# A change to a kernel

A Trainium2 kernel in raw Bass. Each change is traced through the code before it is run; then its result is given, and at the end why.

## The inputs

From the reference program:

~~~python
D_MODEL = 1024
BATCH = 1
SEQ = 512
DEPTH = 2
GRID_W = 64
CTX_LEN = 256
HEAD_DIM = 64
GROUP_W = D_MODEL // 4
N_HEADS = GROUP_W // HEAD_DIM
N_KV_HEADS = N_HEADS // 2
GQ = N_HEADS // N_KV_HEADS
KV_W = N_KV_HEADS * HEAD_DIM
IN_W = 5 * GROUP_W + 2 * (GROUP_W + 2 * KV_W)
SHORT_CONV = 3
CONF_CONV = 31
WINDOW = 128
Q_BLOCK = 128
N_EXPERTS = 16
EXPERT_FF = D_MODEL
CAPACITY_FACTOR = 2
ROPE_THETA = 10000.0
EPS = 1e-6
DEPTH_2 = 1
ROPE_THETA_2 = 500000.0
D_FF = 2816
MLA_HEADS = 8
MLA_Q_RANK = 256
MLA_KV_RANK = 128
MLA_NOPE = 64
MLA_ROPE = 32
MLA_V = 64
MLA_WIDTH = MLA_HEADS * MLA_V
DIFF_HEADS = 4
DIFF_HEAD_DIM = 64
DIFF_ROT = DIFF_HEAD_DIM // 4
DIFF_WIDTH = DIFF_HEADS * 2 * DIFF_HEAD_DIM
IN_SPLITS = (MLA_Q_RANK, MLA_KV_RANK, MLA_ROPE, DIFF_WIDTH, DIFF_WIDTH, DIFF_WIDTH, D_MODEL, D_MODEL)
IN_COLS = sum(IN_SPLITS)
_first_inputs = second_inputs
_narrow_inputs = second_inputs
_drawn_inputs = setup_inputs
def setup_inputs(seed=0):
    out = dict(first_inputs(seed))
    for name, value in second_inputs(seed + 1).items():
        if name != "x":
            out[name + "_2"] = value
    return out
def setup_inputs(seed=0):
    import zlib
    import numpy as np
    out = dict(_drawn_inputs(seed))
    spreads = {}
    factors = {'sink': 8.0,
     'q_norm_g': 8.0,
     'k_norm_g': 8.0,
     'diff_lam_q2_2': 7.208,
     'diff_lam_k2_2': 7.208}
    for name, (base, spread) in spreads.items():
        noise = np.random.default_rng([zlib.crc32(name.encode()), seed]).standard_normal(out[name].shape)
        drawn = base * np.exp(spread * noise) if base else spread * noise
        out[name] = __import__('jax').numpy.asarray(drawn.astype(out[name].dtype))
    for name, factor in factors.items():
        out[name] = (out[name] * factor).astype(out[name].dtype)
    return out
~~~

## The kernel

This version passes the check below. Parts that the changes do not touch are left out, as marked.

~~~python
import itertools
from contextlib import ExitStack
import numpy as np
import concourse.bass as bass
from concourse import mybir
F32 = mybir.dt.float32
U32 = mybir.dt.uint32
I32 = mybir.dt.int32
F32R = mybir.dt.float32r
BF16 = mybir.dt.bfloat16
ALU = mybir.AluOpType
ACT = mybir.ActivationFunctionType
AX = mybir.AxisListType
P = 128
D = 1024
KD = D // P
SEQ = 512
CTX = 256
ST = SEQ // P
CT = CTX // P
NTOK = SEQ + CTX
LAYERS = 2
HD = 64
# ... lines 24 to 26 left out
EXPERTS = 16
CAP_X = 2 * SEQ // EXPERTS
CAP_C = 2 * CTX // EXPERTS
# ... lines 30 to 63 left out
ADA_BANK = 7
# ... lines 65 to 68 left out
HALF_LANE, C_LANE = 32, 64
# ... lines 70 to 82 left out
    def at(self, signal, n):
        return self.base.get(signal, 0) + n
# ... lines 85 to 162 left out
        self.eng, self.sem, self.n, self.turns = eng, sem, 0, 0
# ... lines 164 to 177 left out
def block_one_stages(a):
# ... lines 179 to 185 left out
    for l in range(LAYERS):
# ... lines 187 to 196 left out
        parts = 2 if l == 0 else 1
# ... lines 198 to 201 left out
        for lo, hi in spans:
            g = (hi // P) * parts - 1
            units.append((weight_unit(a["w_in"][l], (lo, hi)), (g % banks, g // banks)))
        units.append((None, ((groups - 1) % banks, (groups - 1) // banks)))
        stages.append(Stage("conv_in", l, bank_uses=[(groups - b + banks - 1) // banks for b in range(banks)] + ([CT] * 2 if l else []),
                            units=units, parts=parts, banks=banks,
                            signals=dict(dict(tables_loaded=16 * 5, angles=1, sines=1, lam_sum=1, lam_exp=1, mean_root=CT, h_ready=CT,
                                                      spread=CT, spread_taken=CT) if l else {}, in_modulated=0 if l else KD * parts,
                                         in_high=KD * parts, in_low0=KD // 2 * parts, in_low1=KD // 2 * parts,
# ... lines 211 to 218 left out
        stages.append(Stage(
            "attend", l, groups=groups,
            signals=dict(rowmax_full=units, rowmax_free=units, neg_max=len(groups), shift_full=len(groups), shift_done=len(groups),
# ... lines 222 to 224 left out
                         prob_read=events - sum(len(group.steps[-1].parts) for group in groups if group.kind == 1), mixed=2 * len(groups), mixed_taken=4 * len(groups))))
# ... lines 226 to 235 left out
        both = tiles > ST
        own = {name: EXPERTS for name in ("x_full", "x_done", "silu_x", "act_x", "act_done", "y_x")}
        if both:
            own.update({name: EXPERTS for name in ("c_full", "c_done", "silu_ctx", "act_c", "y_high", "y_c")})
        own.update({f"piece{i}": 16 * EXPERTS for i in range(8)})
        own.update({f"piece{i}": 8 * EXPERTS for i in range(8, PIECES)})
        own["gates_loaded"] = 64 if both else 32
# ... lines 243 to 249 stand in the diff
                            signals=dict(own, tokens_loaded=16,
                                         gu_read=4 * EXPERTS, d_read=4 * EXPERTS)))
    return stages
def block_two_stages(a):
    def unit(source, rows, cols):
        (r0, r1), (c0, c1) = rows, cols
        k = (r1 - r0) // P
        def load(slot):
            out = slot[:, 0:k * (c1 - c0)].rearrange("p (k n) -> p k n", k=k)
            return out, source[r0:r1, c0:c1].rearrange("(k p) n -> p k n", p=P)
# ... lines 260 to 280 left out
    for half in range(2):
# ... lines 282 to 319 left out
class PlanTwo:
# ... lines 321 to 325 left out
        self.turned = [self.use(6 if p < PROJECT_STEPS or p % 2 else 1) for p in range(n)]
        self.sums = [self.use(7 if g < PROJECT_STEPS // 2 or g % 2 else 2) for g in range(n // 2)]
# ... lines 328 to 338 left out
        rows = sorted(((2 * self.first_pair[self.units[2 * g][1]] + 12, 1, g) if self.units[2 * g][0] else (2 * g + 4, 0, g))
                      for g in range(n // 2))
# ... lines 341 to 355 left out
    def finished_tile(self, step):
        return self.first_pair.index(step // 2) if step >= 0 and step % 2 == 0 and step // 2 in self.first_pair else None
    def probs_on_act(self, p):
        return self.units[p][0] == 1 and self.units[p][3] == 0
def two_blocks_kernel(nc, a, out, stages):
    with ExitStack() as ctx:
        def sb(name, shape, dtype=F32):
            return ctx.enter_context(nc.sbuf_tensor(name, shape, dtype))
# ... lines 364 to 367 left out
        sem = Semaphores()
        mods_rows = [nc.dram_tensor(f"mods_rows{l}", [2, 6 * D], F32).ap() for l in range(LAYERS)]
        h_rows = [nc.dram_tensor(f"h_rows{l}", [NTOK, D], F32).ap() for l in range(LAYERS)]
        moe_rows = nc.dram_tensor("moe_rows", [NTOK, D], F32).ap()
        bank = ctx.enter_context(nc.psum_tensor("bank", [P, BANKS, BANK], F32))
        slots_at = (nc.sbuf_base + 31) // 32 * 32
        slots = sb("slots", [P, SLOTS, SLOT])
        X_at = (nc.sbuf_base + 31) // 32 * 32
        X = sb("X", [P, ST + CT, D])
        HT_at = (nc.sbuf_base + 31) // 32 * 32
        HT = sb("HT", [P, KD, NTOK])
        ident = sb("ident", [P, P])
        band_at = (nc.sbuf_base + 31) // 32 * 32
        band = sb("band", [P, 2, P])
        mean_at = (nc.sbuf_base + 31) // 32 * 32
        mean_of = sb("mean_of", [P, P])
        rope_at = (nc.sbuf_base + 31) // 32 * 32
        rope_cos = sb("rope_cos", [P, ST, HD])
        rope_sin = sb("rope_sin", [P, ST, HD])
        head_gain = sb("head_gain", [P, LAYERS, 6, HD])
        conv_a_w = sb("conv_a_w", [P, LAYERS, 2, TAPS_A])
        conv_b_w = sb("conv_b_w", [P, LAYERS, 2, TAPS_B])
        conv_vec = sb("conv_vec", [P, 3, LAYERS, 2])
        sink = sb("sink", [P, LAYERS, HEADS])
        router = sb("router", [P, LAYERS, KD, EXPERTS])
        silu_c = sb("silu_c", [P, KD, 32])
        eps = sb("eps", [P, 1])
# ... lines 395 to 401 stand in the diff
        gain_row = nc.alloc_sbuf_tensor_at("gain_row", [P, D], F32, offset=rope_at)
        qk_diff = gain_row[:, :]
        diff_turn_a = nc.alloc_sbuf_tensor_at("diff_turn_a", [P, 2 * D_W // HD * D_ROT // 2], F32, offset=rope_at + 4 * D)
        arena_at = (nc.sbuf_base + 31) // 32 * 32
        arena = sb("arena", [P, 20736])
# ... lines 407 to 409 left out
        at = [0]
        def carve_rounded(name, *shape):
            first = at[0]
            at[0] += int(np.prod(shape))
            assert at[0] <= arena.shape[1], at[0]
            return rounded(name, arena_at, first, *shape)
        def carve(*shape):
            n = int(np.prod(shape))
            v = arena[:, at[0]:at[0] + n]
            at[0] += n
            assert at[0] <= arena.shape[1], at[0]
            if len(shape) == 2:
                return v.rearrange("p (a b) -> p a b", a=shape[0])
            if len(shape) == 3:
                return v.rearrange("p (a b c) -> p a b c", a=shape[0], b=shape[1])
            return v
        PAD_A, PAD_B = TAPS_A // 2, TAPS_B // 2
# ... lines 427 to 433 left out
        h_ring = arena[:, at[0] - 4 * D - (ST + CT) * 2 * P - 2 * NTOK:at[0] - 2 * D].rearrange("p (a b) -> p a b", b=D)
        tail_rows = arena[:, at[0] - 4 * D:at[0]].rearrange("p (a b) -> p a b", b=D)
        join_rows = arena[:, at[0] - 7 * D:at[0] - D].rearrange("p (a b) -> p a b", b=D)
        join_gains = arena[:, 0:2 * D].rearrange("p (a b) -> p a b", b=D)
        assert at[0] - 7 * D >= 2 * LEN_A + 2 * LEN_B
        at_probs = at[0]
        out_mods = arena[:, at_probs:at_probs + 6 * D].rearrange("p (a b) -> p a b", a=6)
# ... lines 441 to 444 left out
        flat_QKT = arena[:, at_moe:at_moe + 4 * NTOK + (ST + CT) * 640 + 192]
# ... lines 446 to 448 left out
        flat_probs = arena[:, at_probs:at_probs + 4 * NTOK]
# ... lines 450 to 467 left out
        ada_pieces = arena[:, at_probs:at_probs + 4 * HALF_SLOT].rearrange("p (a b) -> p a b", a=4)
        after_pieces = arena[:, at_probs + 4 * HALF_SLOT:]
        ada_rows = after_pieces[:, 0:THIRDS * 512].rearrange("p (a b) -> p a b", a=THIRDS)
        assert at_probs + 4 * HALF_SLOT + THIRDS * 512 + 512 <= arena.shape[1]
# ... lines 472 to 478 left out
        u_sq = sig
        u_rstd = mod.rearrange("p a b -> p (a b)")[:, 0:NTOK]
        NS = CAP_X + CAP_C
# ... lines 482 to 489 stand in the diff
        gate_x, act_x = [gate_0, xs_c[:, 0, :]], [act_0, xs_c[:, 1, :]]
        more_pieces = arena[:, at_probs - 2 * HALF_SLOT:at_probs].rearrange("p (a b) -> p a b", a=2)
        assert 2 * LEN_A + 2 * LEN_B + 6 * 512 <= at_probs - 2 * HALF_SLOT
        at[0] = at_probs
        down_pieces = carve(4, HALF_SLOT)
        aff = carve(ST + CT, EXPERTS)
        aff_lanes = carve(2, C_LANE + 32)
        affT, top = carve(HALF), carve(CAP_X)
        places = carve(CAP_X).bitcast(U32)
# ... lines 499 to 505 stand in the diff
        flat_X = X[:, :, :].rearrange("p t n -> p (t n)")
        last_x, last_c = now[:, 12:13], now[:, 13:14]
        token_ids = [conv_a_in[:, 0, PAD_A:PAD_A + SEQ], arena[:, 2 * D:2 * D + SEQ]]
        spread_x = conv_a_in[:, 1, PAD_A:PAD_A + SEQ]
        marks = [flat_HT[:, 2816:2816 + SEQ], arena[:, 2 * D + SEQ:2 * D + 2 * SEQ]]
        token_of_x = gate_of_c
        spread_c = conv_b_in[:, 0, PAD_B:PAD_B + CTX]
        assert 2 * D + 2 * SEQ <= 2 * LEN_A + 2 * LEN_B
        moe_gate_x, moe_gate_c = flat_HT[:, 2304:2816], flat_HT[:, 2816:3328]
# ... lines 515 to 517 left out
        at[0] = 0
# ... lines 519 to 527 left out
        at[0] = at_y
# ... lines 529 to 532 left out
        diff_turn_b = arena[:, 20480:20480 + 2 * D_W // HD * D_ROT // 2]
        assert at_y + KD * SEQ == 20480 and 2 * D_W <= D
        at[0] = 0
# ... lines 536 to 547 left out
        at[0] = 0
# ... lines 549 to 658 left out
        def tile_cols(t):
            return slice(t * P, t * P + P)
        block = ctx.enter_context(nc.Block())
        @block.sync
        def _(sp):
# ... lines 664 to 679 left out
            for stage in stages:
# ... lines 681 to 704 left out
                def load_piece(expert, i):
                    source = (a["w_gate"], a["w_up"])[i % 2][l] if i < 8 else a["w_down"][l]
                    q = i // 2 if i < 8 else i % 4
                    if isinstance(expert, int):
                        source = source[expert]
                    else:
                        source = source[bass.ds(expert, 1), :, :].rearrange("a d f -> (a d) f")
# ... lines 712 to 750 left out
        def _(pe):
# ... lines 752 to 791 left out
            def last_sums(st, t, b):
                experts_of = [other for other in stages if other.name == "experts"][0]
                if t == 0:
                    pe.wait_ge(sem["spread_ready"], experts_of.at("spread_ready", 1))
                    pe.wait_ge(sem["y_x"], experts_of.at("y_x", EXPERTS))
                if t == ST - 1:
# ... lines 798 to 808 stand in the diff
                    last_sums(st, t, 2 * t)
                pe.wait_ge(sem["spread_taken"], st.at("spread_taken", ST))
                for t in range(ST):
                    pe.wait_ge(sem["h_ready"], st.at("h_ready", t + 1))
# ... lines 813 to 830 left out
            def sums_and_last(st, t):
                of = stages[st.number - 1]
                if t == 0:
                    pe.wait_ge(sem["spread_ready"], of.at("spread_ready", EXPERTS))
                    pe.wait_ge(sem["y_x"], of.at("y_x", EXPERTS))
                pe.wait_ge(sem["spread_taken"], of.at("spread_taken", ST * (EXPERTS - 2) + t + 1))
                for h in range(2):
                    rows = slice(64 * h, 64 * h + 64)
                    pe.matmul(bank[:, 2 * t + h, :], ident[:, :], X[:, t, 512 * h:512 * h + 512], start=True, stop=False)
                    mm = pe.matmul(bank[:, 2 * t + h, :], marks[(EXPERTS - 1) % 2][rows, tile_cols(t)], y_x[rows, (EXPERTS - 1) % 2, :],
# ... lines 841 to 857 left out
            def conv_in(st):
                banks = st.facts["banks"]
                parts = st.facts["parts"]
# ... lines 861 to 888 left out
            def qkv(st):
                def turned(i):
# ... lines 891 to 913 left out
            def attend(st):
                groups = st.facts["groups"]
                q_ext = Q_ext(st.layer)
                def row_scores(unit):
# ... lines 918 to 947 left out
                    pe.matmul(bank[:, b + 1, 0:CTX], q, kT[:, SEQ:NTOK], start=True, stop=True).then_inc(sem["rowmax_full"], 1)
# ... lines 949 to 1045 left out
            def conv_out(st):
                parts = [(0, SEQ)] + ([(SEQ, NTOK)] if st.layer == 0 else [])
                out_stage = stage_behind(st)
                def mean(n, source):
                    pe_may_fill(pe, st, 6, n)
                    for q, (lo, hi) in enumerate(parts):
                        product(bank[:, 6 + q, 0:hi - lo], [(mean_of[:, :], s[:, lo:hi]) for s in source],
                                sem["full6"] if q == len(parts) - 1 else None)
# ... lines 1054 to 1101 left out
            def route(st):
                both = st.facts["tiles"] > ST
                lanes = C_LANE + EXPERTS if both else HALF_LANE + EXPERTS
# ... lines 1105 to 1111 left out
                turned = [(n, pair_at[0:EXPERTS, n, :]) for n in ((0, 1, 2, 3) if both else (0, 1, 2))]
# ... lines 1113 to 1116 left out
            def experts(st):
                both = st.facts["both"]
                def turn_rows(half, count):
                    pe.wait_ge(sem[f"gathered{half}"], count)
# ... lines 1121 to 1178 left out
                def spread_tiles(e, first):
                    for t in (first, first + 1):
                        n = ST * e + t
                        if t == 0:
                            pe.wait_ge(sem["spread_ready"], st.at("spread_ready", e + 1))
                            pe.wait_ge(sem["y_x"], st.at("y_x", e + 1))
# ... lines 1185 to 1236 left out
            def ffn_up(st):
                for c in range(F_CHUNKS):
                    b = 2 * (c % 4)
                    for n in range(2):
# ... lines 1241 to 1244 left out
                        up_columns(st, c, n, slice(0, SEQ), sem[f"full{b + n}"])
            def ffn_down(st):
                def add(k, t, half):
# ... lines 1248 to 1278 left out
            def latent_in(st):
# ... lines 1280 to 1282 left out
                def turned(i):
# ... lines 1284 to 1314 left out
            def latent_qk(st):
                out_stage, latent_stage = stage_behind(st), stages[st.number - 1]
                first_parts = PlanTwo().projections(0)
                def turned(i):
# ... lines 1319 to 1346 left out
            def attend_two(st):
# ... lines 1348 to 1382 left out
                def turn(what, i, use):
                    if what == "y":
                        pe.wait_ge(sem["y_rows"], st.at("y_rows", plan.rows_done[i]))
# ... lines 1386 to 1405 left out
            def merge(st):
                for c in range(KD):
                    b, cols = 4 * (c % 2), tile_cols(c % 4)
                    for n, (m, source, ks) in enumerate(((1, 0, range(KD)), (0, 1, range(KD // 2)),
# ... lines 1410 to 1415 left out
                        for k in ks:
                            if c == 0:
                                pe.wait_ge(sem["rows_split"], st.at("rows_split", KD * source + k + 1))
# ... lines 1419 to 1454 left out
        def _(act):
# ... lines 1456 to 1474 left out
            def ada(st):
# ... lines 1476 to 1486 left out
                own = stage_behind(st)
                for c in range(IN_RING[0]):
                    high_columns(own, c)
                for n in range(2 * KD):
                    k, (lo, hi) = in_part(n)
                    act.wait_ge(sem["in_modulated"], own.at("in_modulated", n + 1))
                    act.activation(in_hT_high[0][:, k, lo:hi], HT[:, k, lo:hi], ACT.Copy).then_inc(sem["in_high"], 1)
            def join(st):
                own = stage_behind(st)
# ... lines 1496 to 1530 left out
            def conv_in(st):
                banks = st.facts["banks"]
                parts = st.facts["parts"]
# ... lines 1534 to 1553 left out
            def qkv(st):
# ... lines 1555 to 1560 left out
                def take_turned(i):
                    keys_only = st.layer == 1 and i >= ST
                    q_ext = Q_ext(st.layer)
                    for kind in range(2):
                        b = 6 + kind
                        act.wait_ge(sem[f"full{b}"], at_bank(st, b, i))
                        turned = bank[:, b, 0:3 * P].rearrange("p (k n) -> p k n", n=P)
# ... lines 1568 to 1594 left out
            def attend(st):
# ... lines 1596 to 1615 left out
                def take_outcome(group):
# ... lines 1617 to 1620 left out
                    for j in range(2):
                        y, sums = slice(HD * j, HD * j + HD), slice(HD * (1 - j), HD * (1 - j) + HD)
                        act.wait_ge(sem["mixed"], st.at("mixed", 2 * group.number + 1 + j))
                        act.activation(total[y, 0:n], bank[sums, 6 + j, 0:n], ACT.Copy).then_inc(sem["mixed_taken"], 1)
# ... lines 1625 to 1733 left out
            def experts(st):
# ... lines 1735 to 1747 left out
                def outcome(e):
                    act.wait_ge(sem["d_read"], st.at("d_read", 4) + e * 4)
                    if not (isinstance(e, int) and e == 0):
                        act.wait_ge(sem["y_c"], st.at("y_c", 0) + e)
                    act.activation(y_high[0:64, :], bank[64:P, 6, :], ACT.Copy).then_inc(sem["y_high"], 1)
# ... lines 1753 to 1881 left out
            def attend_two(st):
# ... lines 1883 to 1886 left out
                def exponentials(p):
# ... lines 1888 to 1890 left out
                    if p >= 3:
                        turned, done = plan.turned[p - 3]
                        act.wait_ge(sem[f"full{turned}"], at_bank(st, turned, done))
# ... lines 1894 to 1940 left out
            def merge(st):
                def rows(source, x):
                    for k in range(KD):
                        act.activation(mergeT_high[source][:, k, :], x[:, k, 0:SEQ], ACT.Copy).then_inc(sem["rows_high"], 1)
# ... lines 1945 to 1974 left out
        def _(dve):
# ... lines 1976 to 1983 left out
            def take_third(n):
# ... lines 1985 to 1993 left out
                dve.tensor_tensor(v, bank[:, ADA_BANK, :], ada_bias[:, third, :], ALU.add).then_inc(sem["ada_taken"], 1)
# ... lines 1995 to 2000 left out
                dve.scalar_tensor_tensor(v, v, 1.0, norm_gain[lo:lo + 64, :], ALU.add, ALU.mult).then_inc(sem["mods_rows"], 1)
            def take_mods(l):
                dve.wait_ge(sem["mods_turned"], l + 1)
                turned = bank[:, ADA_BANK, :].rearrange("p (c j r) -> p c j r", c=4, j=4)
# ... lines 2005 to 2024 left out
            def ada(st):
# ... lines 2026 to 2039 left out
                own = stage_behind(st)
# ... lines 2041 to 2053 left out
            def add_last(st, t, b, n):
# ... lines 2055 to 2057 left out
                dve.tensor_tensor(X[:, t, :], X[:, t, :], flat_bank[:, b * BANK:b * BANK + D], ALU.add).then_inc(sem["spread_taken"], 1)
            def join(st):
                own = stage_behind(st)
# ... lines 2061 to 2108 left out
            def conv_in(st):
                banks = st.facts["banks"]
                parts = st.facts["parts"]
# ... lines 2112 to 2150 left out
            def qkv(st):
# ... lines 2152 to 2154 left out
                for i in range(ST + CT):
# ... lines 2156 to 2164 left out
                    dve.tensor_reduce(small[:, h0:6], sq, AX.X, ALU.add).then_inc(sem["head_sums"], 1)
# ... lines 2166 to 2169 left out
                    if i < ST:
                        all_heads = z_tok[:, i % 2, :].rearrange("p (h d) -> p h d", d=HD)
                        swap = z_tok[:, i % 2, :].rearrange("p (h b d) -> p h b d", b=2, d=HD // 4)
                        turned = rope_b.rearrange("p (h b d) -> p h b d", b=2, d=HD // 4)
# ... lines 2174 to 2292 left out
            def w_out(st):
# ... lines 2294 to 2301 left out
                for i in range(tiles):
# ... lines 2303 to 2310 left out
                    dve.tensor_tensor(X[:, i, :], X[:, i, :], h, ALU.add).then_inc(sem["residual"], 1)
# ... lines 2312 to 2316 left out
                    dve.tensor_tensor(h, h, out_mods[:, row + 2, :], ALU.add).then_inc(sem["rows_ready"], 1)
                take_turned(tiles - 1)
            def route(st):
                tiles = st.facts["tiles"]
                both, spans = tiles > ST, tiles // 2
                lanes = C_LANE + EXPERTS if both else HALF_LANE + EXPERTS
# ... lines 2323 to 2330 left out
                step(dve.tensor_reduce(small[:, 8:8 + tiles], v, AX.X, ALU.add))
# ... lines 2332 to 2337 left out
                dve.tensor_copy(affT[0:lanes, :], bank[0:lanes, 1, 0:HALF]).then_inc(sem["free1"], 1)
                dve.wait_ge(sem["free1"], at_bank(st, 1, 0))
                rounds = CAP_X // 8
                for r in range(rounds):
                    ranked = slice(0, lanes if 8 * r < CAP_C else HALF_LANE + EXPERTS)
                    cols, values = slice(8 * r, 8 * r + 8), affT[ranked, :]
# ... lines 2344 to 2347 left out
                first, second, context = slice(0, EXPERTS), slice(HALF_LANE, HALF_LANE + EXPERTS), slice(C_LANE, C_LANE + EXPERTS)
                def again(v, count):
                    return v.unsqueeze(1).broadcast_to([EXPERTS, count, v.shape[-1]])
                at_x = slot_at[first, :]
                step.later(dve.tensor_copy(second_top[first, :], top[second, ::-1]))
                step.later(dve.tensor_scalar(at_x, places[second, ::-1], float(HALF), None, ALU.add))
                step.later(dve.tensor_copy(first_at[first, :], places[first, :]))
                if both:
                    dve.tensor_copy(pair_at[first, 3, :].rearrange("p (a n) -> p a n", a=4), again(places[context, 0:CAP_C], 4))
                    dve.tensor_copy(pair_gate[first, 1, :].rearrange("p (a n) -> p a n", a=4), again(top[context, 0:CAP_C], 4))
# ... lines 2358 to 2362 left out
                step(dve.copy_predicated(at_x, in_first[first, :].bitcast(U32), first_at[first, :]))
                dve.tensor_copy(pair_at[first, 2, :].rearrange("p (a n) -> p a n", a=2), again(at_x, 2))
                for n in range(2):
                    ins = dve.tensor_copy(pair_at[first, n, :].rearrange("p (a n) -> p a n", a=4), again(slot_at[first, 32 * n:32 * n + 32], 4))
# ... lines 2367 to 2382 stand in the diff
                else:
                    dve.tensor_copy(token_of_x, turned[:, 2, :])
                dve.tensor_copy(gate_of_x, turned[:, 4, :]).then_inc(sem["free3"], 1)
            def experts(st):
# ... lines 2387 to 2406 left out
                def outcome(e, half):
                    step.later(dve.tensor_copy(now[:, half:half + 1], gate_of_x[:, bass.ds(e, 1)]))
                    if both:
                        step.later(dve.tensor_copy(now[0:64, 2 + half:3 + half], gate_of_c[0:64, bass.ds(e, 1)]))
                    else:
                        step.later(dve.tensor_copy(now[:, 12 + half:13 + half], token_of_x[:, bass.ds(e, 1)]))
                    step.wait_for(0)
                    if isinstance(e, int) and e == 0:
                        dve.wait_ge(sem["gates_loaded"], st.at("gates_loaded", st.signals["gates_loaded"]))
                        dve.wait_ge(sem["tokens_loaded"], st.at("tokens_loaded", 16))
                    if not both:
                        dve.tensor_scalar(marks[half], token_ids[1], now[:, 12 + half:13 + half], None, ALU.is_equal).then_inc(sem["spread_ready"], 1)
# ... lines 2419 to 2432 stand in the diff
                        dve.wait_ge(sem["spread"], st.at("spread", t + 1) + e * ST)
                        dve.tensor_tensor(X[:, t, :], X[:, t, :], flat_bank[:, at_spread:at_spread + D], ALU.add).then_inc(sem["spread_taken"], 1)
                def turn(e, half, done=None):
                    if done is not None and not both:
# ... lines 2437 to 2456 left out
                outcome(EXPERTS - 2, 0)
                if not both:
                    add_tiles(EXPERTS - 3, 2)
                    add_tiles(EXPERTS - 2, 0)
# ... lines 2461 to 2467 stand in the diff
                outcome(EXPERTS - 1, 1)
            def angles(st):
                dve.wait_ge(sem["tables_loaded"], st.at("tables_loaded", 16 * 5))
                step(dve.tensor_tensor(lam_in[:, 0:2, :], lam_in[:, 0:2, :], lam_in[:, 2:4, :], ALU.mult))
                dve.tensor_reduce(lam[:, 0:2], lam_in[:, 0:2, :], AX.X, ALU.add).then_inc(sem["lam_sum"], 1)
# ... lines 2473 to 2475 left out
                turn = 2 * np.pi
                parts = [6.28125]
                parts.append(float(np.float32(np.round((turn - parts[0]) * 2 ** 21) / 2 ** 21)))
                parts.append(float(np.float32(turn - parts[0] - parts[1])))
                for table, quarter in ((sin2, 0.0), (cos2, 0.25)):
                    v = table[:, :, :]
                    step(dve.tensor_scalar(whole, angle, float(1 / turn), quarter, ALU.mult, ALU.add))
                    step(dve.tensor_scalar(whole, whole, ROUND, None, ALU.add))
                    step(dve.tensor_scalar(whole, whole, ROUND, None, ALU.subtract))
                    source = angle
                    for part in parts:
                        step(dve.scalar_tensor_tensor(v, whole, -part, source, ALU.mult, ALU.add))
                        source = v
                    step(dve.tensor_scalar(v, v, float(quarter * turn), None, ALU.add))
# ... lines 2490 to 2526 left out
            def ffn_down(st):
                for k in range(DOWN_AHEAD, F_CHUNKS):
                    split_down(st, k)
                for t in range(ST + 1):
                    if t < ST:
                        for half in range(2):
# ... lines 2533 to 2535 left out
                            dve.scalar_tensor_tensor(v, bank[:, b, :], 0.5, v, ALU.mult, ALU.add).then_inc(sem[f"free{b}"], 1)
# ... lines 2537 to 2596 left out
            def attend_two(st):
# ... lines 2598 to 2623 left out
                def rows_of_y(g):
# ... lines 2625 to 2633 left out
                    if kind == 0:
                        dve.tensor_tensor(y.rearrange("p (s d) -> p s d", s=2),
                                          bank[:, b, 0:P].rearrange("p (s d) -> p s d", s=2), per_row(r, 2, L_V), ALU.mult)\
                           .then_inc(sem["y_rows"], 1)
                        dve.wait_ge(sem["y_rows"], st.at("y_rows", plan.rows_done[g]))
                    else:
# ... lines 2640 to 2642 left out
                        dve.scalar_tensor_tensor(y, bank[:, b, P:2 * P], small[:, 60:61], y, ALU.mult, ALU.add).then_inc(sem["y_sum"], 1)
                        dve.wait_ge(sem["y_sum"], st.at("y_sum", k + 1))
                    dve.memset(small[:, 90:91], 0.0).then_inc(sem[f"free{b}"], 1)
                def normed(tile):
# ... lines 2647 to 2649 left out
                    for h in range(D_HEADS):
                        g = plan.first_pair[tile] + h
                        y = y_rows2[:, g % 8, :]
                        dve.scalar_tensor_tensor(y, y, small[:, 68 + c + h:69 + c + h], subln[:, :], ALU.mult, ALU.mult)\
                           .then_inc(sem["y_rows"], 1)
# ... lines 2655 to 2667 left out
            def merge(st):
                def rows(source, x):
                    for k in range(KD):
                        dve.wait_ge(sem["rows_high"], st.at("rows_high", KD * source + k + 1))
                        dve.tensor_tensor(mergeT_low[source][:, k, 0:SEQ], x[:, k, 0:SEQ],
                                          mergeT_high[source][:, k, :].bitcast(F32), ALU.subtract).then_inc(sem["rows_split"], 1)
# ... lines 2674 to 2677 left out
                for c in range(KD):
# ... lines 2679 to 2691 left out
                    dve.tensor_tensor(out_, out_, gates[:, 1, :], ALU.add).then_inc(sem["merged"], 1)
# ... lines 2693 to 2720 left out
        def _(pool):
# ... lines 2722 to 2742 left out
            def ada(st):
# ... lines 2744 to 2748 left out
                for dst, src in constants:
                    pool.dma_start(dst[tuple([slice(None)] * len(dst.shape))], src).then_inc(sem["constants"], 16)
# ... lines 2751 to 2768 left out
            def join(st):
                for t in range(ST + CT):
                    pool.dma_start(X[:, t, :], moe_rows[t * P:(t + 1) * P, :]).then_inc(sem[f"tile_loaded{t}"], 16)
# ... lines 2772 to 2781 left out
            def attend(st):
                l = st.layer
                parts = [(0, SEQ)] + ([(SEQ, NTOK)] if l == 0 else [])
# ... lines 2785 to 2800 left out
                for part, (lo, hi) in enumerate(parts):
                    dst = HT[:, 2, lo:hi]
                    for k in range(TAPS_B):
# ... lines 2804 to 2808 left out
                        pool.tensor_tensor(dst, other, products[:, n % 4, 0:hi - lo], ALU.add).then_inc(sem["tap_added"], 1)
# ... lines 2810 to 2827 left out
            def w_out(st):
                tiles, ring = st.facts["tiles"], h_ring.shape[1]
                for i in range(tiles):
# ... lines 2831 to 2834 left out
                    if st.layer == 0:
                        pool.dma_start(moe_rows[i * P:(i + 1) * P, :], X[:, i, :]).then_inc(sem["sums_begun"], 16)
                pool.wait_ge(sem["rows_stored"], st.at("rows_stored", 16 * tiles))
                if st.layer == 0:
                    pool.wait_ge(sem["sums_begun"], st.at("sums_begun", 16 * tiles))
            def experts(st):
                both = st.facts["both"]
# ... lines 2842 to 2848 stand in the diff
                        dst = xs[:, half, 256 * n:256 * n + 256] if n < 2 else xs_c[:, half, 0:256]
                        pool.indirect_dma_start(dst, None, rows, bass.IndirectOffsetOnAxis(ap=at[n], axis=0))\
                            .then_inc(sem[f"gathered{half}"], 16)
                def index_ready():
                    step.later(pool.tensor_tensor(done_mark[:, 3:4], eps[:, :], eps[:, :], ALU.add))
                def take_index(n, kinds, first, e):
                    step(pool.tensor_copy(tail[:, n:n + kinds], index[:, first:first + kinds, bass.ds(e, 1)].rearrange("p a b -> p (a b)")))
                for half in range(2):
                    gather([index[:, n, half:half + 1] for n in range(kinds)], half)
                for row, gate in ((0, moe_gate_x), (1, moe_gate_c)) if both else ((0, moe_gate_x),):
# ... lines 2859 to 2865 left out
                pool.dma_start(token_ids[st.layer], a["token_ids"]).then_inc(sem["tokens_loaded"], 16)
                step.wait_for(0)
                if both:
                    pool.tensor_copy(done_mark[:, 2:3], eps[:, :]).then_inc(sem["y_free"], 2)
# ... lines 2870 to 2873 left out
                gather([index[:, n, 2:3] for n in range(kinds)], 0)
                def turn(e, half, more):
                    if more:
# ... lines 2877 to 2879 left out
                        take_index(column, kinds, 0, e + 3)
                        if both:
                            pool.wait_ge(sem["x_full"], st.at("x_full", 2) + e)
                            pool.wait_ge(sem["c_full"], st.at("c_full", 2) + e)
                        index_ready()
# ... lines 2885 to 2898 stand in the diff
                    step.begin_loop(pair, 8 if both else 4)
                    for h in range(2):
                        turn(pair * 2 + (1 + h), 1 - h, True)
                step.end_loop(EXPERT_PAIRS)
                for e in range(2 * EXPERT_PAIRS + 1, EXPERTS - 1):
                    turn(e, e % 2, False)
                if both:
                    pool.wait_ge(sem["y_free"], st.at("y_free", EXPERTS + 1))
# ... lines 2907 to 2921 left out
def rope_tables():
    quarter = HD // 4
    inv = np.float32(10000.0) ** (-np.arange(quarter, dtype=np.float32) / np.float32(quarter))
    row = np.repeat(np.arange(SEQ // GRID_W), GRID_W).astype(np.float32)
    col = (np.arange(SEQ) % GRID_W).astype(np.float32)
    ar, ac = row[:, None] * inv, col[:, None] * inv
    ang = np.concatenate([ar, ar, ac, ac], axis=-1)
    sign = np.repeat(np.array([-1, 1, -1, 1], np.float32), quarter)
    return np.cos(ang), np.sin(ang) * sign
def host_arrays(i):
    def tiles(v):
        return np.ascontiguousarray(v.reshape(ST, P, -1).transpose(1, 0, 2))
    def by_channel(v):
        v = v.reshape(LAYERS, 2, P, *v.shape[2:])
        return np.ascontiguousarray(np.moveaxis(v, 2, 0))
    def column_rows(v):
        out = np.zeros((LAYERS, 4, 32, *v.shape[2:]), np.float32)
# ... lines 2939 to 2941 left out
    j, q = np.arange(P)[None, :], np.arange(P)[:, None]
    band = np.stack([np.where(j >= q, 0.0, MASKED), np.where(j <= q, 0.0, MASKED)], 1).astype(np.float32)
    pair = np.stack([i["c"].reshape(D), i["c_ctx"]])
    gains = np.concatenate([np.repeat(i["q_norm_g"][:, None], 4, 1), np.repeat(i["k_norm_g"][:, None], 2, 1)], 1)
    host = dict(
        x=i["x"][0], ctx=i["ctx"][0], c_pair=np.ascontiguousarray(pair.reshape(2, KD, P).transpose(2, 1, 0)),
        ident=np.eye(P, dtype=np.float32), band=band, rope_cos=tiles(cos), rope_sin=tiles(sin),
        head_gain=np.ascontiguousarray(np.broadcast_to(gains[None], (P, LAYERS, 6, HD))),
        conv_a_w=by_channel(i["conv_a_w"].transpose(0, 2, 1)), conv_b_w=by_channel(i["conv_b_w"].transpose(0, 2, 1)),
        conv_vec=np.ascontiguousarray(np.stack([by_channel(i[n]) for n in ("conv_b_b", "conv_ln_g", "conv_ln_b")], 1)),
        sink=np.ascontiguousarray(np.broadcast_to(i["sink"][None], (P, LAYERS, HEADS))),
        router_w=np.ascontiguousarray(i["router_w"].reshape(LAYERS, KD, P, EXPERTS).transpose(2, 0, 1, 3)),
        ada_b=column_rows(i["ada_b"].reshape(LAYERS, THIRDS, 4, 512).transpose(0, 2, 1, 3)),
# ... lines 2955 to 2961 stand in the diff
    def rows(v):
        return np.ascontiguousarray(np.broadcast_to(v[None], (P, *v.shape)))
    host.update(
        freq=rows(inv), lam_2=rows(lams), subln_2=rows(i["diff_subln_2"][0]),
        positions_2=np.ascontiguousarray(i["positions_2"].reshape(ST, P).T),
        latent_gain=np.ascontiguousarray(np.concatenate([i["mla_q_norm_2"][0], i["mla_kv_norm_2"][0]]).reshape(3, P).T),
        w_proj_2=np.concatenate([i["w_proj_mla_2"][0], i["w_proj_diff_2"][0]]), final_g=i["final_g"],
        ffn1_norm_2=i["ffn1_norm_2"][0], mix_norm_2=i["mix_norm_2"][0], ffn2_norm_2=i["ffn2_norm_2"][0],
        final_norm_2=i["final_norm_2"])
    for name in ("ffn1_w_gate_2", "ffn1_w_up_2", "ffn1_w_down_2", "w_in_2", "mla_w_uq_2", "mla_w_ukv_2", "w_out_2",
                 "ffn2_w_gate_2", "ffn2_w_up_2", "ffn2_w_down_2"):
        host[name] = i[name][0]
    for name in ("ada_w", "w_in", "w_out", "w_gate", "w_up", "w_down"):
        host[name] = i[name]
    return host
def kernel(**inputs):
    import concourse.bacc as bacc
    from concourse.bass_utils import run_bass_kernel_spmd
    host = host_arrays({name: np.asarray(v) for name, v in inputs.items()})
    nc = bacc.Bacc("TRN2", target_bir_lowering=False, num_devices=1)
    arrays, dram = {}, {}
    for name, v in host.items():
        v = np.ascontiguousarray(v)
# ... lines 2985 to 2992 left out
~~~

## The check

Each version is built for the chip and then run in the instruction-level simulator with its race detector on. The run must end, and the outputs must be finite and agree with the reference within bounds. A version can fail by a data race, a semaphore race, a deadlock, NaN or inf, wrong values, a read of memory that it has not written, or a refusal by the build. The simulator fills memory that was never written with NaN and refuses most reads of bytes that still belong to an earlier tile.

## Change 1, to the kernel above

~~~diff
--- before.py
+++ after.py
@@ -243,7 +243,7 @@
         for half in range(2):
             own[f"gathered{half}"] = (3 if both else 2) * 8 * EXPERTS
         if both:
-            own.update(scattered=2 * 16 * (EXPERTS - 1), y_free=EXPERTS + 1, spread_ready=1)
+            own.update(scattered=16 * (EXPERTS - 1), y_free=EXPERTS + 1, spread_ready=1)
         else:
             own.update(spread_ready=EXPERTS, spread=ST * (EXPERTS - 1), spread_taken=ST * (EXPERTS - 1))
         stages.append(Stage("experts", l, repeat_units=SLOTS, tiles=tiles, both=both,
@@ -395,7 +395,7 @@
         junk = sb("junk", [P, D], BF16)
         small = sb("small", [P, 96])
         done_mark = sb("done_mark", [P, 4])
-        lane_of = sb("lane_of", [P, 4])
+        lane_of = sb("lane_of", [P, 3])
         mod_cols = sb("mod_cols", [P, LAYERS, 2, 2, KD])
         band_round = nc.alloc_sbuf_tensor_at("band_round", [P, P], F32R, offset=band_at)
         ident_round = nc.alloc_sbuf_tensor_at("ident_round", [P, P], F32R, offset=mean_at)
@@ -482,8 +482,11 @@
         at[0] = 2 * LEN_A + 2 * LEN_B
         xs = carve(2, 512)
         xs_c = carve(2, 512)
+        at_y_rows = at[0]
         y_x = carve(2, 512)
         y_c = carve(2, 512)
+        y_rows = arena[:, at_y_rows:at_y_rows + 2 * D].rearrange("p (a h n) -> p a h n", a=2, h=2)
+        x_lanes, c_lanes = slice(0, CAP_X), slice(CAP_X, CAP_X + CAP_C)
         y_high, gate_0, gate_c = carve(512), carve(512), carve(512)
         act_0, act_c = carve(512), carve(512)
         assert at[0] <= at_probs
@@ -499,7 +502,7 @@
         first_at, second_top, in_first = carve(CAP_X), carve(CAP_X), carve(CAP_X)
         slot_at = carve(CAP_X)
         pair_at, pair_gate = carve(4, P), carve(2, P)
-        index = carve(5, EXPERTS).bitcast(U32)
+        index = carve(4, EXPERTS).bitcast(U32)
         gate_of_x, gate_of_c = carve(EXPERTS), carve(EXPERTS)
         now = carve(16)
         flat_HT = HT[:, :, :].rearrange("p k n -> p (k n)")
@@ -798,11 +801,10 @@
                     pe.wait_ge(sem["y_c"], experts_of.at("y_c", EXPERTS))
                 for h in range(2):
                     if t < ST:
-                        rows = slice(64 * h, 64 * h + 64)
-                        mm = pe.matmul(bank[:, b + h, :], spread_x[rows, tile_cols(t)], y_x[rows, 1, :], start=True, stop=True)
+                        mm = pe.matmul(bank[:, b + h, :], spread_x[x_lanes, tile_cols(t)], y_rows[x_lanes, 1, h, :], start=True, stop=True)
                     else:
-                        rows = slice(32 * h, 32 * h + 32)
-                        mm = pe.matmul(bank[:, b + h, :], spread_c[rows, tile_cols(t - ST)], y_c[rows, 1, :], start=True, stop=True)
+                        mm = pe.matmul(bank[:, b + h, :], spread_c[c_lanes, tile_cols(t - ST)], y_rows[c_lanes, 1, h, :],
+                                       start=True, stop=True)
                 mm.then_inc(sem["spread"], 1)
             def join(st):
                 for t in range(ST):
@@ -2367,16 +2369,16 @@
                 ins.then_inc(sem["ranked"], 1)
                 dve.wait_ge(sem["full3"], at_bank(st, 3, 0))
                 turned = bank[:, 3, 0:6 * EXPERTS].rearrange("p (a n) -> p a n", n=EXPERTS)
-                def rows_of(n, count, source, parts, lane):
-                    return dve.tensor_scalar(index[:, n:n + count, :], turned[:, source:source + count, :], float(parts),
-                                             lane_of[:, lane:lane + 1], ALU.mult, ALU.add)
+                def rows_of(n, count, source, parts, lane, lanes=slice(0, P)):
+                    return dve.tensor_scalar(index[lanes, n:n + count, :], turned[lanes, source:source + count, :], float(parts),
+                                             lane_of[lanes, lane:lane + 1], ALU.mult, ALU.add)
                 ins = rows_of(0, 2, 0, 4, 0)
                 if both:
                     ins = rows_of(2, 1, 3, 4, 1)
                 ins.then_inc(sem["indexed"], 1)
-                rows_of(3, 1, 2, 2, 2)
                 if both:
-                    rows_of(4, 1, 3, 2, 3)
+                    rows_of(3, 1, 2, 1, 2, x_lanes)
+                    rows_of(3, 1, 3, 1, 2, c_lanes)
                     dve.tensor_copy(gate_of_c, turned[:, 5, :])
                     dve.tensor_copy(last_c, turned[:, 3, EXPERTS - 1:EXPERTS])
                     dve.tensor_copy(last_x, turned[:, 2, EXPERTS - 1:EXPERTS])
@@ -2419,14 +2421,23 @@
                     dve.wait_ge(sem["d_read"], st.at("d_read", 4) + e * 4)
                     if both:
                         dve.wait_ge(sem["y_free"], st.at("y_free", 1) + e)
-                    dve.scalar_tensor_tensor(y_x[:, half, :], bank[:, 5, :], now[:, half:half + 1], moe_gate_x, ALU.mult, ALU.mult)\
-                       .then_inc(sem["y_x"], 1)
-                    if both:
-                        dve.wait_ge(sem["y_high"], st.at("y_high", 1) + e)
-                        y = y_c[0:64, half, :]
-                        step(dve.tensor_tensor(y, bank[0:64, 6, :], y_high[0:64, :], ALU.add))
-                        dve.scalar_tensor_tensor(y, y, now[0:64, 2 + half:3 + half], moe_gate_c[0:64, :], ALU.mult, ALU.mult)\
-                           .then_inc(sem["y_c"], 1)
+                    if not both:
+                        dve.scalar_tensor_tensor(y_x[:, half, :], bank[:, 5, :], now[:, half:half + 1], moe_gate_x, ALU.mult, ALU.mult)\
+                           .then_inc(sem["y_x"], 1)
+                        return
+                    for h in range(2):
+                        rows = slice(64 * h, 64 * h + 64)
+                        ins = dve.scalar_tensor_tensor(y_rows[x_lanes, half, h, :], bank[rows, 5, :], now[rows, half:half + 1],
+                                                       moe_gate_x[rows, :], ALU.mult, ALU.mult)
+                    ins.then_inc(sem["y_x"], 1)
+                    dve.wait_ge(sem["y_high"], st.at("y_high", 1) + e)
+                    y = y_high[0:64, :]
+                    step(dve.tensor_tensor(y, bank[0:64, 6, :], y, ALU.add))
+                    for h in range(2):
+                        rows = slice(32 * h, 32 * h + 32)
+                        ins = dve.scalar_tensor_tensor(y_rows[c_lanes, half, h, :], y[rows, :], now[rows, 2 + half:3 + half],
+                                                       moe_gate_c[rows, :], ALU.mult, ALU.mult)
+                    ins.then_inc(sem["y_c"], 1)
                 def add_tiles(e, first):
                     for t in (first, first + 1):
                         at_spread = SPREAD_BANKS[t % 2] * BANK
@@ -2461,7 +2472,7 @@
                 product_of(EXPERTS - 1, 1)
                 if both:
                     dve.tensor_scalar(spread_x, token_ids[0], last_x, None, ALU.is_equal)
-                    dve.tensor_scalar(spread_c[0:64, :], token_ids[0][0:64, 0:CTX], last_c[0:64, :], None, ALU.is_equal)\
+                    dve.tensor_scalar(spread_c[c_lanes, :], token_ids[0][c_lanes, 0:CTX], last_c[c_lanes, :], None, ALU.is_equal)\
                        .then_inc(sem["spread_ready"], 1)
                 else:
                     add_tiles(EXPERTS - 2, 2)
@@ -2842,7 +2853,6 @@
                 tail = now.bitcast(U32)
                 tokens = st.facts["tiles"] * P
                 rows = h_rows[st.layer][0:tokens, :].rearrange("t (q n) -> (t q) n", q=4)
-                sums = moe_rows[:, :].rearrange("t (h n) -> (t h) n", h=2)
                 kinds = 3 if both else 2
                 def gather(at, half):
                     for n in range(kinds):
@@ -2885,14 +2895,15 @@
                         gather([tail[:, column + n:column + n + 1] for n in range(kinds)], 1 - half)
                     if not both:
                         return
-                    take_index(8, 2, 3, e)
+                    take_index(8, 1, 3, e)
                     pool.wait_ge(sem["y_x"], st.at("y_x", 1) + e)
                     pool.wait_ge(sem["y_c"], st.at("y_c", 1) + e)
                     index_ready()
-                    for rows_of_y, index in ((y_x[:, half, :], tail[:, 8:9]), (y_c[0:64, half, :], tail[0:64, 9:10])):
-                        pool.indirect_dma_start(sums, bass.IndirectOffsetOnAxis(ap=index, axis=0), rows_of_y, None,
-                                                compute_op=ALU.add).then_inc(sem["scattered"], 16)
-                    pool.wait_ge(sem["scattered"], st.at("scattered", 32) + e * 32)
+                    lanes = CAP_X + CAP_C
+                    pool.indirect_dma_start(moe_rows[:, :], bass.IndirectOffsetOnAxis(ap=tail[0:lanes, 8:9], axis=0),
+                                            y_rows[0:lanes, half, :, :].rearrange("p h n -> p (h n)"), None,
+                                            compute_op=ALU.add).then_inc(sem["scattered"], 16)
+                    pool.wait_ge(sem["scattered"], st.at("scattered", 16) + e * 16)
                     pool.tensor_tensor(done_mark[:, 2:3], eps[:, :], eps[:, :], ALU.add).then_inc(sem["y_free"], 1)
                 turn(0, 0, True)
                 with pool.Fori(0, EXPERT_PAIRS) as pair:
@@ -2955,7 +2966,7 @@
         norm_gains=column_rows(np.concatenate([i["norm2_g"].reshape(LAYERS, 2, 512), i["norm1_g"].reshape(LAYERS, 2, 512)], 1)))
     lane = np.arange(P)
     host["token_ids"] = np.ascontiguousarray(np.broadcast_to(np.arange(SEQ, dtype=np.float32), (P, SEQ)))
-    host["lane_of"] = np.ascontiguousarray(np.stack([lane // 32, 4 * SEQ + lane // 32, lane // 64, 2 * SEQ + lane // 32 % 2], 1).astype(np.float32))
+    host["lane_of"] = np.ascontiguousarray(np.stack([lane // 32, 4 * SEQ + lane // 32, np.where(lane < CAP_X, 0, SEQ)], 1).astype(np.float32))
     inv = np.concatenate([np.power(np.float32(THETA), np.float32(-2.0) * np.arange(r // 2, dtype=np.float32) / np.float32(r))
                           for r in (ROT, D_ROT)]).astype(np.float32)
     lams = np.stack([i[f"diff_lam_{n}_2"][0] for n in ("q1", "q2", "k1", "k2")])
~~~

### Trace

1. Hunks in order.
 - Stage counts: `scattered` goes from `2 * 16 * (EXPERTS - 1)` to `16 * (EXPERTS - 1)`.
 - `lane_of` shrinks from `[P, 4]` to `[P, 3]`.
 - A view `y_rows` [P, 2, 2, 512] is laid over `y_x` and `y_c`; `x_lanes` and `c_lanes` are added.
 - `index` goes from 5 to 4 kinds.
 - PE `last_sums`: new operand partitions and columns, same banks and semaphore.
 - `route`: `rows_of` takes lanes; `index[:, 3]` is built in two parts.
 - DVE `outcome`: the `both` branch writes `y_rows` by halves; the context sum is made in place in `y_high`.
 - `spread_c` is written on `c_lanes`.
 - Pool: `sums` is removed, `take_index(8, 1, 3, e)`, one scatter instead of two.
 - Host: `lane_of` has three columns.

2. Constants. `CAP_X = 2*512/16 = 64` and `CAP_C = 2*256/16 = 32`, so `x_lanes` is 0:64, `c_lanes` is 64:96 and the scatter covers 96 lanes. `y_x` and `y_c` are adjacent carves of 1024 floats. `y_rows` covers exactly those 2048: half 0 is the old `y_x`, half 1 the old `y_c`. Nothing outside the pair is touched.

3. Do the lanes carry the right tokens? `pair_at[first, 3]` is `again(places[context, 0:CAP_C], 4)`, so after the transpose lane p holds context place p%32; lanes 64..95 hold 0..31. `pair_at[first, 2]` repeats `at_x` twice, so lanes 0..63 hold all 64 places. The factor is now 1, and `lane_of` column 2 is 0 below lane 64 and SEQ=512 above. Rows therefore run 0..511 for x and 512..767 for context, inside `moe_rows` [768, 1024]. Layer 1 (`both` false) no longer writes `index[:, 3]`, and its `turn` returns before `take_index(8, ...)`. Closed.

4. Do the data match those rows? Old x index: `2*token + lane//64`, so bank 5 rows 64h.. are column half h. New: `y_rows[x_lanes, half, h, :]` from `bank[rows, 5, :]` with rows 64h..64h+63. The old context index used `lane//32 % 2`; the new code uses rows 32h of `y`. Gates are read on the same source lanes. `"p h n -> p (h n)"` gives 1024 contiguous floats in column order. Values are right.

5. Are the DVE operands legal? The x write reads PSUM, `now` and `moe_gate_x` all starting at 0 or 64, and writes at 0. The context write reads `y`, `now` and `moe_gate_c` all at 0 or 32, and writes at 64. The Trainium skill's VectorE page warns of two SBUF tensor inputs that start in different quadrants; here the SBUF inputs share one. Only one tensor input comes from PSUM. Shifting output partitions already occurs in `at_x` from `places[second, ...]`. Legal.

6. Is the in-place `y_high` safe? ACT writes `y_high[0:64]` and increments `y_high`; DVE waits `at("y_high", 1) + e`, adds in place under `step(...)`, then reads twice. For e=0 ACT needs no wait. For e=1 it waits `y_c >= 1`, for e=7 `>= 7`, for e=15 `>= 15`. The increment is on the h=1 operation, the last reader. The h=0 reader is ahead of it in DVE's queue, which the Trainium skill's PSUM page calls strict FIFO. Likewise `y_x` rises on the second x write. `y_c` remains one per expert, total 16. `step` calls per outcome remain two `later` and one `step`, so loop counts hold.

7. Buffer reuse and `scattered`. `y_free` begins at 2 and each scatter adds 1. Outcome 0 waits 1, outcome 1 waits 2, outcome 2 waits 3 (scatter 0 finished), outcome 15 waits 16 (scatter 13 finished). Half e%2 is thus free before it is rewritten. Scatter e waits `16 + 16e`: 16 at e=0, 128 at e=7, 240 at e=14, against a declared 16*15 = 240. The Pool loop still has four `step` increments per turn (two `take_index`, two `index_ready`), and `begin_loop(pair, 8 ...)` holds.

8. Do the two parts now sharing a DMA collide? Pool waits both `y_x` and `y_c` before issuing. Within an expert x tokens are distinct, context tokens are distinct, and the ranges are disjoint. That meets the DMA page's unique-destination rule for accumulates. The next accumulate follows the full `scattered` count, so no read-modify-write is lost. `tail[:, 8:9]` is rewritten only after that wait.

9. Who writes `index[96:128, 3, :]`? `take_index` copies all partitions: `tail[:, n:n + kinds]` from `index[:, first:first + kinds, ...]`. The two `rows_of` calls fill only 0:64 and 64:96, whereas the old call filled 128. Lanes 96..127 of kind 3 are stale. Are those bytes ever written? `index` starts 96+192+256+64+64+192+64+512+256 = 1696 floats past `down_pieces` (`HALF` taken as 256). `ada_rows` starts at the same place and takes `THIRDS*512` = 1536. The assert reserves 512 more, 1536..2048, which contains kind 3 (1744..1759). What lives there is in lines left out. A `norm_gain` there is plausible, since its host array comes from `column_rows` with 4*32 = 128 rows, but this is not shown. The stale words reach only `tail[96:128, 8]`. The scatter reads `tail[0:96, 8:9]`, so neither address nor value can go wrong. Only a check on the copy itself could object, if the bytes had never been written.

10. PE `last_sums`. `spread_x[x_lanes]` and `y_rows[x_lanes, 1, h, :]` both start at 0 with K=64. `spread_c[c_lanes]` and `y_rows[c_lanes, 1, h, :]` both start at 64 with K=32, a legal row position. Expert 15 uses half 1. `spread_c` is written on 64:96 from `token_ids[0]` and `last_c`; `last_c` copies every lane of `turned[:, 3, ...]`, so lane 64+i holds place i. Both h products of a tile land in separate banks.

11. Could join overwrite the moved read? The x sums used to read the second half of `y_x`; they now read the region of `y_c`. The old context sums read the second 512 of that region, after the x sums in PE order. A join write spanning the whole region had to wait for them. The exact position of `join_rows` is not printed; no conflict appears.

12. `lane_of` [P, 3] matches the host's three stacked columns. Space shrinks. `sums` and the old loop have no printed user left.

13. Ranking: no certain fault is found. The riskiest new access is the full-partition copy of `index[:, 3]`, whose upper 32 lanes this stage leaves unwritten. It is made harmless in value by `tail[0:lanes, 8:9]`, and the bytes lie in arena space used earlier. The combined scatter is closed by the `y_x` and `y_c` waits. Forecast: it passes, with a residual chance of an uninitialised read.

Verdict before the run: it passes the check (chance of passing: 80 in 100).

### Result

The version read memory that it had not written, or went out of bounds.

~~~text
RuntimeError: Attempt to read data for sbuf tensor arena (id: 31) accessed memory that's potentially conflicting with
  - out_w_high_81 (line 408, 
~~~

## Trying a fix

Step 9 names the likely read: take_index(8, 1, 3, e) copies 128 lanes of index kind 3, while the two rows_of calls fill 0:96. The cut message has an arena read meeting bytes of out_w_high_81. Those lanes need a write; the other moved reads stay within written lanes.

~~~diff
--- before.py
+++ after.py
@@ -2379,5 +2379,5 @@
                 if both:
                     rows_of(3, 1, 2, 1, 2, x_lanes)
-                    rows_of(3, 1, 3, 1, 2, c_lanes)
+                    rows_of(3, 1, 3, 1, 2, slice(CAP_X, P))
                     dve.tensor_copy(gate_of_c, turned[:, 5, :])
                     dve.tensor_copy(last_c, turned[:, 3, EXPERTS - 1:EXPERTS])
~~~

The second rows_of now fills lanes 64:128 from a turned plane and a lane_of column that both hold 128 lanes, so the copy into tail meets only written index words. Lanes 64:96 keep their values, and the scatter still reads 0:96. No count, space or order changes. Starting at partition 64 with 64 lanes is already used. The remaining risk is that the cut message means a different arena read. Chance of passing: 88 in 100.

The patched version passed the check.

The pass confirms that writing lanes 96:128 of `index` kind 3 ends the refused read; the patched version was not run on a chip. The patch cures it: the copy now meets written words, in place of stale ones. It adds no wait and keeps the single 96-lane scatter, at the price of 32 lanes whose values nobody uses. Narrowing the kind 3 copy in `take_index` to 0:96 is the other place to mend, untried.

## Why change 1 failed

The deciding rule is the check's own: it refuses most reads of bytes that still belong to an earlier tile, this copy among them, whether or not the value copied is used later. Before the change, `rows_of(3, 1, 2, 2, 2)` and `rows_of(4, 1, 3, 2, 3)` each wrote all 128 partitions, which protected the full copy.

In the printed code a chip would not be harmed: the scatter takes only `tail[0:lanes, 8:9]`.

The trace in hindsight. Step 9 found the place: "Lanes 96..127 of kind 3 are stale." It went wrong in letting the later consumer decide, and in "Only a check on the copy itself could object, if the bytes had never been written." The stated check also refuses most reads of bytes of an earlier tile, so step 13's "arena space used earlier" was no reassurance: where the earlier use went through another tensor laid over `arena`, as the message reports, this read is refused.

The full-partition source in `take_index`, beside `c_lanes` ending at 96, showed the uncovered read before the run. The guess of `norm_gain` as occupant, which the trace itself marked as not shown, is not the tensor that the message names.

Step 13's "no certain fault is found" and its forecast of a pass fall with step 9. The trace named no second fault, and the pass of the patched version shows none.

To carry over. When a full-partition write is split into lane ranges, check that the ranges cover every partition that each later instruction reads, even lanes whose values are never used. In reused memory, most reads of bytes owned by an earlier tensor fail this check, just as reads of unwritten ones do.
